# A change to a kernel

A Trainium2 kernel in raw Bass. Each change is traced through the code before it is run; then its result is given, and at the end why.

## The inputs

From the reference program:

~~~python
D_MODEL = 2048
BATCH = 1
SEQ = 256
DEPTH = 1
CHUNK = 64
N_META = 16
LEFT_PAD = CHUNK - N_META
Q_BLOCK = 128
MLA_HEADS = 16
Q_LORA = 512
KV_LORA = 512
QK_NOPE = 128
QK_ROPE = 64
V_HEAD = 128
MLA_WIDTH = MLA_HEADS * V_HEAD
MLA_SCALE = (QK_NOPE + QK_ROPE) ** -0.5
RET_HEADS = 8
RET_DK = 256
RET_DV = 256
RET_WIDTH = RET_HEADS * RET_DV
ROPE_BASE = 10000.0
IN_SIZES = (Q_LORA, KV_LORA, QK_ROPE, RET_HEADS * RET_DK, RET_HEADS * RET_DK, RET_WIDTH, RET_WIDTH, D_MODEL, D_MODEL)
IN_WIDTH = sum(IN_SIZES)
N_GROUPS = 4
EXPERTS_PER_GROUP = 8
N_EXPERTS = N_GROUPS * EXPERTS_PER_GROUP
TOP_K = 2
D_FF_EXPERT = 512
MOE_BLOCK = 128
ALPHA = (2.0 * DEPTH) ** 0.25
BETA = (8.0 * DEPTH) ** -0.25
LN_EPS = 1e-5
kernel_name = 'hybrid_mla_retention_hmoe_deepnorm'
_drawn_inputs = setup_inputs
def setup_inputs(seed: int = 0) -> dict:
    key = jax.random.key(seed)
    ks = jax.random.split(key, 24)
    f32 = jnp.float32
    def nrm(k, shape, scale):
        return jax.random.normal(k, shape, f32) * scale
    return {
        'x': nrm(ks[0], (BATCH, SEQ, D_MODEL), 1.0),
        'meta': nrm(ks[1], (N_META, D_MODEL), 1.0),
        'ln_in_g': 1.0 + nrm(ks[2], (D_MODEL,), 0.02),
        'ln_in_b': nrm(ks[3], (D_MODEL,), 0.02),
        'w_in': nrm(ks[4], (DEPTH, D_MODEL, IN_WIDTH), D_MODEL ** -0.5),
        'w_uq': nrm(ks[5], (DEPTH, Q_LORA, MLA_HEADS * (QK_NOPE + QK_ROPE)), Q_LORA ** -0.5),
        'w_ukv': nrm(ks[6], (DEPTH, KV_LORA, MLA_HEADS * (QK_NOPE + V_HEAD)), KV_LORA ** -0.5),
        'cq_g': 1.0 + nrm(ks[7], (DEPTH, Q_LORA), 0.02),
        'ckv_g': 1.0 + nrm(ks[8], (DEPTH, KV_LORA), 0.02),
        'ret_gn_g': 1.0 + nrm(ks[9], (DEPTH, RET_WIDTH), 0.02),
        'w_pa': nrm(ks[10], (DEPTH, MLA_WIDTH, D_MODEL), BETA * MLA_WIDTH ** -0.5),
        'w_pb': nrm(ks[11], (DEPTH, RET_WIDTH, D_MODEL), BETA * RET_WIDTH ** -0.5),
        'w_out': nrm(ks[12], (DEPTH, D_MODEL, D_MODEL), BETA * D_MODEL ** -0.5),
        'ln1_g': 1.0 + nrm(ks[13], (DEPTH, D_MODEL), 0.02),
        'ln1_b': nrm(ks[14], (DEPTH, D_MODEL), 0.02),
        'w_group': nrm(ks[15], (DEPTH, D_MODEL, N_GROUPS), D_MODEL ** -0.5),
        'b_group': nrm(ks[16], (DEPTH, N_GROUPS), 0.01),
        'w_expert': nrm(ks[17], (DEPTH, D_MODEL, N_EXPERTS), D_MODEL ** -0.5),
        'b_expert': nrm(ks[18], (DEPTH, N_EXPERTS), 0.01),
        'w1': nrm(ks[19], (DEPTH, N_EXPERTS, D_MODEL, D_FF_EXPERT), D_MODEL ** -0.5),
        'w3': nrm(ks[20], (DEPTH, N_EXPERTS, D_MODEL, D_FF_EXPERT), D_MODEL ** -0.5),
        'w2': nrm(ks[21], (DEPTH, N_EXPERTS, D_FF_EXPERT, D_MODEL), BETA * D_FF_EXPERT ** -0.5),
        'ln2_g': 1.0 + nrm(ks[22], (DEPTH, D_MODEL), 0.02),
        'ln2_b': nrm(ks[23], (DEPTH, D_MODEL), 0.02),
    }
def setup_inputs(seed=0):
    import zlib
    import numpy as np
    out = dict(_drawn_inputs(seed))
    spreads = {}
    factors = {'w_uq': 2.671,
     'cq_g': 8.0,
     'ckv_g': 8.0,
     'ret_gn_g': 32.166,
     'b_expert': 16.603,
     'ln2_g': 22.495,
     'ln2_b': 22.981,
     'b_group': 40.806}
    for name, (base, spread) in spreads.items():
        noise = np.random.default_rng([zlib.crc32(name.encode()), seed]).standard_normal(out[name].shape)
        drawn = base * np.exp(spread * noise) if base else spread * noise
        out[name] = __import__('jax').numpy.asarray(drawn.astype(out[name].dtype))
    for name, factor in factors.items():
        out[name] = (out[name] * factor).astype(out[name].dtype)
    return out
~~~

## The kernel

This version passes the check below. Parts that the changes do not touch are left out, as marked.

~~~python
from contextlib import ExitStack
import concourse.bass as bass
from concourse import mybir
F32 = mybir.dt.float32
F32R = mybir.dt.float32r
I32 = mybir.dt.int32
U32 = mybir.dt.uint32
ALU = mybir.AluOpType
ACT = mybir.ActivationFunctionType
AXX = mybir.AxisListType.X
P = 128
D_MODEL = 2048
KD = D_MODEL // P
N_META = 16
SEQ = 256
TT = SEQ // P
LT = N_META + SEQ
# ... lines 18 to 20 left out
H_MLA, NOPE, ROPE, VH = 16, 128, 64, 128
RANK = 512
KR = RANK // P
MLA_SCALE = (NOPE + ROPE) ** -0.5
MLA_PAIRS = H_MLA // 2
H_RET, DK = 8, 256
RET_PAIRS = H_RET // 2
C_CQ, C_CKV, C_KR = 0, 512, 1024
# ... lines 29 to 38 left out
U = 2048
# ... lines 40 to 42 left out
N_CKV = 0
N_CQ = N_CKV + 4
N_KR = N_CQ + 4
N_KV = N_KR + 1
N_Q = N_KV + MLA_PAIRS
# ... lines 48 to 53 left out
def need(eng, sem, value):
    if not isinstance(value, int) or value > 0:
        eng.wait_ge(sem, value)
class Chain:
    def __init__(self, eng, sem):
        self.eng, self.sem, self.count, self.shift = eng, sem, 0, 0
    def after(self, ins):
        ins.then_inc(self.sem, 1)
# ... lines 62 to 68 left out
def moe_trunk(nc, ins, out):
# ... lines 70 to 78 left out
    def sem(name):
        return ctx.enter_context(nc.semaphore(name))
    with ctx:
        raw1 = place("raw1", [P, RING1, U], 0)
        wl = place("wl", [P, RING1, U], 0, F32R)
        wh = place("wh", [P, RING1, U], 65536, F32R)
# ... lines 85 to 107 left out
        SEEN = [(t, slice(64 * c, 64 * (c + 1)), KT0 * t, KT0 * t + (KT0, KT1)[t] - 64 * (1 - c))
# ... lines 109 to 115 left out
        cos_a = place("cos_a", [P, LT], 201728)
        sin_a = place("sin_a", [P, LT], 202816)
# ... lines 118 to 134 left out
        ident = place("ident", [P, P], K0)
        rot = place("rot", [P, P], K0 + 512)
        ones = place("ones", [P, P], K0 + 1024)
        cos_b = place("cos_b", [P, LT], K0 + 1536)
        sin_b = place("sin_b", [P, LT], K0 + 2624)
        kr = place("kr", [P, 2, LT], K0 + 3712)
        lngb = place("lngb", [P, 2, KD], K0 + 6336)
        lng, lnb = lngb[:, 0, :], lngb[:, 1, :]
        cg = place("cg", [P, 2, KR], K0 + 6464)
        gng = place("gng", [P, KD], K0 + 6496)
# ... lines 145 to 152 left out
        gap = place("gap", [P, 1], K0 + 7072 + 512)
        grow = place("grow", [2 * KD, P], K0 + 7072)
        nmu0 = place("nmu0", [P, TT], K0 + 7776)
        negm = place("negm", [P, TT + 1], K0 + 7872)
        nmr = place("nmr", [P, TT + 1], K0 + 7904)
        rs0 = place("rs0", [P, TT], K0 + 7840)
# ... lines 159 to 165 stand in the diff
        s_wh = sem("s_wh")
        s_wl = sem("s_wl")
        s_wused = sem("s_wused")
        s_half = sem("s_half")
        s_var = sem("s_var")
# ... lines 171 to 190 left out
        s_gc0 = sem("s_gc0")
# ... lines 192 to 222 left out
        s_mth = sem("s_mth")
        s_mtl = sem("s_mtl")
        w_in, w_uq, w_ukv = ins["w_in"][0], ins["w_uq"][0], ins["w_ukv"][0]
        w_pa, w_pb, w_out = ins["w_pa"][0], ins["w_pb"][0], ins["w_out"][0]
        def rows(w, u, c0, width=512):
# ... lines 228 to 240 stand in the diff
        SCRATCH_ROWS = 2 * SEQ
        OUTSIDE = 4 * SCRATCH_ROWS
        raw2 = place("raw2", [P, RING2, U], 0)
        wl2 = place("wl2", [P, RING2, U], 0, F32R)
        wh2 = place("wh2", [P, HELD, U], 65536, F32R)
# ... lines 246 to 287 left out
        before = place("before", [P, P], K0 + 3072)
# ... lines 289 to 366 left out
        def sync_experts(sp):
            def load(turn, x, src):
                n = 24 * turn + x if isinstance(turn, int) else None
                if n is not None and n < RING2:
                    if n < 4:
                        sp.wait_ge(s_ob, 2 * RET_PAIRS + 1)
                    else:
                        sp.wait_ge(s_wused, N_UNITS)
                else:
                    if n == RING2:
                        sp.wait_ge(s_h1, TT)
                        sp.wait_ge(s_lg, 1)
                        sp.dma_start(ln2g[:, :], ins["ln2_g"].broadcast_to([P, D_MODEL])).then_inc(s_ln2, 16)
                    done(sp, turn, x - RING2)
                sp.dma_start(unit_view(raw2, slot2(x)) if len(src.shape) == 3 else raw2[:, slot2(x), :],
                             src).then_inc(s_raw2[slot2(x)], 16)
# ... lines 383 to 412 left out
            sp.dma_start(ln2b[:, :], ins["ln2_b"].broadcast_to([P, D_MODEL])).then_inc(s_ln2b, 16)
# ... lines 414 to 419 left out
        def stage_constants(pool):
            pool.wait_ge(s_m, 9)
            for dst, src in ((ln1g[:, :], ins["ln1_g"].broadcast_to([P, D_MODEL])),
# ... lines 423 to 429 left out
                pool.dma_start(dst, src).then_inc(s_c2, 16)
# ... lines 431 to 454 left out
        def scalar_experts(act):
            def hi(turn, x):
                if x % 24 in XR:
                    return
                act.wait_ge(s_raw2[slot2(x)], landed2(turn, x))
                if isinstance(turn, int) and 24 * turn + x < HELD:
                    act.wait_ge(s_wused, N_UNITS)
                else:
                    done(act, turn, x - HELD)
                nc.scalar.activation(wh2[:, x % HELD, :], raw2[:, slot2(x), :], ACT.Copy).then_inc(s_wh2, 1)
            def gathered(g, par, q, bank=None):
                act.wait_ge(s_gt, 8 * g + q + 1)
                nc.scalar.activation(xg[:, par, 2 * q:2 * q + 2, :, :],
                                     ps[:, bank or 7 - q % 2, :].rearrange("p (k a c) -> p k a c", k=2, a=2),
                                     ACT.Copy).then_inc(s_xg, 1)
            def copy_up(turn, x, j, v):
                done(act, turn, x)
                need(act, s_hm, j)
                nc.scalar.activation(ab[:, v, :], ps[:, v, :], ACT.Copy).then_inc((s_ac, s_bc)[v], 1)
# ... lines 474 to 476 left out
            def outputs(turn, x, j, par, before_):
                done(act, turn, x)
                need(act, s_scat[par], 16 * before_)
                nc.scalar.activation(yall[0:SLOTS, par, :].rearrange("p (b c) -> p b c", b=4), ps[0:SLOTS, 2:6, :],
                                     ACT.Copy, scale=wsc[0:SLOTS, par:par + 1]).then_inc(s_yc, 1)
# ... lines 482 to 518 left out
            def weights_exp():
                for n in range(2):
                    act.wait_ge(s_r1, n + 1)
                    dst = eg if n == 0 else ex
                    nc.scalar.activation(dst[:, :, :], dst[:, :, :], ACT.Exp).then_inc(s_r2, 1)
            hi(0, 0)
            hi(0, 1)
            for t in range(TT):
                act.wait_ge(s_h1, t + 1)
                nc.scalar.activation(xh1[:, t, :, :], mrg[:, t, :].rearrange("q (p k) -> q k p", k=KD),
                                     ACT.Copy).then_inc(s_xh1, 1)
# ... lines 530 to 544 left out
        def vector_experts(dve, own):
# ... lines 546 to 560 left out
            def stream_rest(t):
                dve.wait_ge(s_xh1, t + 1)
                nc.vector.tensor_tensor(xl1[:, t, :, :], mrg[:, t, :].rearrange("q (p k) -> q k p", k=KD),
                                        xh1[:, t, :, :].bitcast(F32), ALU.subtract).then_inc(s_xl1, 1)
            def lo(turn, x):
                if x % 24 in XR:
                    return
                dve.wait_ge(s_wh2, split_units(turn, x) + 1)
                nc.vector.tensor_tensor(wl2[:, slot2(x), :], raw2[:, slot2(x), :], wh2[:, x % HELD, :].bitcast(F32),
                                        ALU.subtract).then_inc(s_wl2, 1)
# ... lines 571 to 621 left out
            def combine_weights():
                own.after(nc.vector.tensor_reduce(rs[:, 2:4], gl, AXX, ALU.max))
                nc.vector.tensor_tensor(eg[:, :, :], gl, b3(rs[:, 2:4], G), ALU.subtract).then_inc(s_r1, 1)
# ... lines 625 to 630 left out
                nc.vector.tensor_tensor(ex[:, :, 1], rs[:, 12:14], rs[:, 14:16], ALU.subtract).then_inc(s_r1, 1)
# ... lines 632 to 661 left out
            def hidden(j, par, before_):
# ... lines 663 to 675 left out
                nc.vector.tensor_tensor(hx[:, :, SLOTS:2 * SLOTS], hv[:, :, :], hx[:, :, 0:SLOTS].bitcast(F32),
                                        ALU.subtract).then_inc(s_hxl, 1)
# ... lines 678 to 764 left out
        def tensor_experts(pe, turn_stream, logits):
# ... lines 766 to 799 left out
            def unit(turn, x, pairs_, start, stop):
# ... lines 801 to 806 left out
                for i, (o, s, c) in enumerate(pairs_):
                    st, sp_ = (start and (i == 0 or not one)), (stop and (i == 3 or not one))
                    if raw:
                        m = nc.tensor.matmul(o, s.bitcast(F32), raw2[:, slot2(x), c:c + 512], start=st, stop=sp_,
                                             skip_group_check=True)
                    else:
                        nc.tensor.matmul(o, s, wh2[:, x % HELD, c:c + 512], start=st, stop=False, skip_group_check=True)
                        m = nc.tensor.matmul(o, s, wl2[:, slot2(x), c:c + 512], start=False, stop=sp_,
                                             skip_group_check=True)
# ... lines 816 to 821 left out
            def mix(turn, j, a, *waits):
# ... lines 823 to 832 left out
                for t in range(TT):
                    m = nc.tensor.matmul(ps[:, 7, 0:2], pd[:, t, a, :], wdc[:, t, a, :], start=t == 0, stop=t == 1,
                                         skip_group_check=True)
                m.then_inc(s_hm, 1)
            def pair(turn, par, first=False, early=False):
                for x in body(first):
# ... lines 839 to 854 left out
                    if early and k == 8:
                        pe.wait_ge(s_mxr, 1)
                        nc.tensor.transpose(ps[0:1, 5, 0:P], rs[:, 18:19], ident[:, :]).then_inc(s_mxt, 1)
# ... lines 858 to 862 left out
                    if k == 8:
                        need(pe, s_bc, j)
                    if k == 12:
                        pe.wait_ge(s_ac, j + 1)
                    if k == 16:
                        pe.wait_ge(s_hxl, j + 1)
                        need(pe, s_ye[1], turn)
# ... lines 870 to 913 left out
            more = pe.value_load(nxi[0:1, 0:1], min_val=0, max_val=ROUNDS - 1)
            with pe.If(more > 0):
                with pe.Fori(0, more) as r:
                    one_round(PAIRS * (r + 1))
        block = ctx.enter_context(nc.Block())
        def unit_width(n):
            return 384 if N_Q <= n < N_GA else 512
        def more_loads(n):
            split = {N_KR: 1, **{N_Q + g: 2 for g in range(MLA_PAIRS)}}
            return sum(m for x, m in split.items() if x <= n and x % RING1 == n % RING1)
        @block.sync
        def _(sp):
            def load(n, turn, dst, src):
                need(sp, s_wused, n - RING1 + 1 + 4 * turn if n >= RING1 or not isinstance(turn, int) or turn else 0)
                sp.dma_start(dst, src).then_inc(s_raw[n % RING1], 16)
            def job(n, turn, w, c0):
                for u in range(4):
                    load(n + u, turn, unit_view(raw1, (n + u) % RING1), rows(w, u, c0))
# ... lines 932 to 938 stand in the diff
            need(sp, s_wused, N_KR - RING1 + 1)
            kr_dst = raw1[:, N_KR % RING1, :].rearrange("p (k n) -> p k n", k=KD)
            kr_src = w_in[:, C_KR:C_KR + ROPE].rearrange("(k p) n -> p k n", p=P)
            sp.dma_start(kr_dst[:, :, 0:ROPE], kr_src).then_inc(s_raw[N_KR % RING1], 16)
            sp.dma_start(kr_dst[:, :, ROPE:2 * ROPE], kr_src).then_inc(s_raw[N_KR % RING1], 16)
            for g in range(MLA_PAIRS):
                load(N_KV + g, 0, unit_view(raw1, (N_KV + g) % RING1), rows(w_ukv, 0, 512 * g))
            for g in range(MLA_PAIRS):
                n = N_Q + g
                sp.wait_ge(s_wused, n - RING1 + 1)
                dst = unit_view(raw1, n % RING1, 384)
                src = rows(w_uq, 0, 384 * g, 384)
                head = NOPE + ROPE
                for to, at, width in ((0, 0, head), (head + ROPE, head, NOPE), (head, head + NOPE, ROPE)):
                    sp.dma_start(dst[:, :, to:to + width], src[:, :, at:at + width]).then_inc(s_raw[n % RING1], 16)
            with sp.Fori(1, 4 + 1) as i:
                job(N_GA, i - 1, w_in, C_GA + 512 * i - 512)
            with sp.Fori(1, 4 + 1) as i:
                job(N_PA, i - 1, w_pa, 512 * i - 512)
            sp.wait_ge(s_oa, H_MLA + 1)
            sp.dma_start(decay[:, :, :], ins["decay"]).then_inc(s_dec, 16)
            sp.dma_start(decay_m[:, :, :], ins["decay_m"]).then_inc(s_dec, 16)
            with sp.Fori(1, RET_PAIRS + 1) as i:
                for j, c in enumerate((C_RK, C_RQ, C_RV, C_RG)):
                    job(N_RET + 4 * j, 4 * (i - 1), w_in, c + 512 * i - 512)
            with sp.Fori(1, 4 + 1) as i:
                job(N_GB, 2 * (i - 1), w_in, C_GB + 512 * i - 512)
                job(N_GB + 4, 2 * (i - 1), w_pb, 512 * i - 512)
            sp.wait_ge(s_wused, N_GB + 28)
            sp.wait_ge(s_gst, 16)
            for j in range(4):
                c = slice(512 * j, 512 * (j + 1))
                sp.dma_start(xr[:, :, c], ins["x"][0, :, c].rearrange("(t p) n -> p t n", p=P)).then_inc(s_rx[j], 16)
                for v in range(2):
                    sp.dma_start(gr[:, v, c], gscr[v:v + 1, c].broadcast_to([P, 512])).then_inc(s_rx[j], 16)
                job(N_OUT, j, w_out, 512 * j)
            sync_experts(sp)
        @block.scalar
        def _(act):
            def hi(n, turn=0):
                landed = 16 * (n // RING1 + 1 + turn + more_loads(n))
                act.wait_ge(s_raw[n % RING1], landed)
                need(act, s_wused, n - RING1 + 1 + 4 * turn if n >= RING1 else 0)
                c = 4 * unit_width(n)
                nc.scalar.activation(wh[:, n % RING1, 0:c], raw1[:, n % RING1, 0:c], ACT.Copy).then_inc(s_wh, 1)
            def affine(b):
                act.wait_ge(s_tr, b + 1)
                need(act, s_hl, b - 3)
                nc.scalar.activation(ht_tmp[:, b % 4, :], ps[:, b % 4, 0:LT], ACT.Identity, bias=lnb[:, b:b + 1],
                                     scale=lng[:, b:b + 1]).then_inc(s_hv, 1)
            def latents(j, last):
                act.wait_ge(s_wused, last + 1)
                b = LAT_BANK[j]
                c = LAT_C0[j]
                nc.scalar.activation(clat[:, j, :, c:LT], ps[:, b:b + 4, c:LT], ACT.Copy)
# ... lines 994 to 998 left out
            def latent_hi(j, count):
                act.wait_ge(s_cn, KR * count)
                c = LAT_C0[j]
                nc.scalar.activation((cqh, ckh)[j][:, :, c:LT], csq[:, j, :, c:LT], ACT.Copy).then_inc(s_ch, 1)
            def key_copy(g):
                act.wait_ge(s_wused, N_KV + g + 1)
                b = 4 * (g % 2)
                nc.scalar.activation(kn[:, 2 * g:2 * g + 2, :], ps[:, b:b + 2, 0:LT], ACT.Copy).then_inc(s_kc, 1)
            def query_copy(g):
                act.wait_ge(s_wused, N_Q + g + 1)
                b = 2 * (g % 4)
                nc.scalar.activation(qro[:, 2 * g + 1, :], ps[:, b + 1, 0:SEQ], ACT.Copy).then_inc(s_qc, 1)
                nc.scalar.activation(qn[:, 2 * g:2 * g + 2, :], ps[:, b, :].rearrange("p (a q) -> p a q", a=2),
                                     ACT.Copy).then_inc(s_qc, 1)
            def softmax(h):
                act.wait_ge(s_mx, h + 1)
                need(act, s_pt, h - 1)
                for t, r, c0, c1 in SEEN:
                    e = nc.scalar.activation(prob[r, h % 2, c0:c1], ps[r, 4 + h % 2, c0:c1], ACT.Exp,
# ... lines 1018 to 1020 left out
            def transposed(h):
                act.wait_ge(s_pt, h + 1)
                need(act, s_pv, h - 1)
                nc.scalar.activation(pt[:, h % 2, :], ps[:, 4 + h % 2, 0:3 * P], ACT.Copy)
                nc.scalar.activation(ptm[0:N_META, h % 2, :], ps[0:N_META, 6 + h % 2, SEQ:2 * SEQ],
                                     ACT.Copy).then_inc(s_ptc, 1)
            def sigmoid_a(c):
                act.wait_ge(s_wused, N_GA + 4 * (c + 1))
                b = 2 * (c % 2)
                nc.scalar.activation(mrg[:, :, 512 * c:512 * (c + 1)], ps[:, b:b + 2, :], ACT.Sigmoid).then_inc(s_g, 1)
            act.wait_ge(s_half, 1)
            nc.scalar.activation(marks[:, 6:7], half[:, 0:1], ACT.Identity).then_inc(s_tab, 1)
# ... lines 1033 to 1046 stand in the diff
                if n == N_CQ + 1:
                    root(1, 1)
                if n == N_KR:
                    latents(0, N_KR - 1)
                if n == N_KV:
                    act.wait_ge(s_wused, N_KR + 1)
                    nc.scalar.activation(krt[:, :], ps[:, 4, 0:LT], ACT.Copy).then_inc(s_krc, 1)
                    root(0, 2)
                if N_KV < n <= N_Q:
# ... lines 1056 to 1062 stand in the diff
                if n == N_CQ + 2:
                    latent_hi(1, 1)
                if n == N_KV + 1:
                    latent_hi(0, 2)
            for i in range(H_MLA + 2):
                if i == 0:
                    query_copy(MLA_PAIRS - 1)
                hi(N_GA + i + 2)
# ... lines 1071 to 1076 left out
            for n in range(N_PA + 2, N_RET):
                hi(n + 2)
            act.wait_ge(s_zero, 1)
            def values(g, x):
                act.wait_ge(s_task, 10 * g + x + 1)
                if x < 2:
                    nc.scalar.activation(vn[:, x, :], ps[:, 6 + x, :], ACT.Copy).then_inc(s_vn, 1)
                else:
                    nc.scalar.activation(vnm[0:N_META, :], ps[0:N_META, 6, :], ACT.Copy).then_inc(s_vn, 1)
            def ret_gate(g):
                act.wait_ge(s_wused, N_RET + 16 * (g + 1))
                nc.scalar.activation(sil[:, :, :], ps[:, 0:2, :], ACT.Sigmoid).then_inc(s_sig, 1)
            def retention(turn, first=False):
                for k in range(16):
                    hi(N_RET + k + 2, 4 * turn)
                    if k == 12:
                        act.wait_ge(s_wused, N_RET + 12 + 16 * turn)
                        act.wait_ge(s_rqr, turn + 1)
                        nc.scalar.activation(vt[:, :, :], ps[:, 2:6, 0:LT], ACT.Copy).then_inc(s_vt, 1)
# ... lines 1096 to 1099 left out
            def gates(turn, first=False):
                for k in range(8):
# ... lines 1102 to 1104 left out
                    hi(N_GB + k + 2, 2 * turn)
                    if k == 4:
                        act.wait_ge(s_wused, N_GB + 4 + 8 * turn)
# ... lines 1108 to 1115 left out
            for b in range(KD):
                act.wait_ge(s_mt, b + 1)
                nc.scalar.activation(oth[:, b, :], ps[:, b % 8, 0:SEQ], ACT.Copy).then_inc(s_mth, 1)
            def turned(j):
                act.wait_ge(s_yt, j + 1)
                act.wait_ge(s_rd, 4)
                nc.scalar.activation(yt[:, 4 * j:4 * j + 4, :],
                                     ps[:, 2 * j:2 * j + 2, :].rearrange("p b (k q) -> p (b k) q", k=2),
                                     ACT.Copy).then_inc(s_ytc, 1)
            for k in range(14):
                hi(N_OUT + k + 2)
            for j in range(4):
                turned(j)
            scalar_experts(act)
        @block.vector
        def _(dve):
            own = Chain(dve, s_dve)
            def lo(n, turn=0):
                dve.wait_ge(s_wh, n + 1 + 4 * turn)
                c = 4 * unit_width(n)
                nc.vector.tensor_tensor(wl[:, n % RING1, 0:c], raw1[:, n % RING1, 0:c],
                                        wh[:, n % RING1, 0:c].bitcast(F32), ALU.subtract).then_inc(s_wl, 1)
# ... lines 1138 to 1149 left out
                nc.vector.tensor_scalar_mul(negm[0:r, t:t + 1], mv[0:r, t, 0:1], -1.0)
                nc.vector.tensor_scalar_add(var[0:r, t:t + 1], mv[0:r, t, 1:2], EPS).then_inc(s_var, 1)
            for tile in tiles:
                moments(*tile)
            dve.wait_ge(s_rstd, 3)
            for c in range(2):
# ... lines 1156 to 1171 stand in the diff
                c = LAT_C0[j]
                nc.vector.tensor_scalar(crs[:, j, c:LT], ps[:, SS_BANK[j], c:LT], 1.0 / RANK, EPS, ALU.mult,
                                        ALU.add).then_inc(s_sv, 1)
            def scale_latents(j, count):
                dve.wait_ge(s_sq, count)
                c = LAT_C0[j]
                own.after(nc.vector.reciprocal(crs[:, j, c:LT], crs[:, j, c:LT]))
                for b in range(KR):
                    nc.vector.scalar_tensor_tensor(csq[:, j, b, c:LT], clat[:, j, b, c:LT], cg[:, j, b:b + 1],
                                                   crs[:, j, c:LT], ALU.mult, ALU.mult).then_inc(s_cn, 1)
            def latent_lo(j, count):
# ... lines 1183 to 1185 left out
                nc.vector.tensor_tensor(l[:, :, c:LT], csq[:, j, :, c:LT], h[:, :, c:LT].bitcast(F32),
                                        ALU.subtract).then_inc(s_cl, 1)
            def rotary_key():
                dve.wait_ge(s_krot, 1)
                own.after(nc.vector.tensor_tensor(krt2[:, :], ps[:, 7, 0:LT], sin_a[:, :], ALU.mult))
                own.after(nc.vector.tensor_tensor(krt[:, :], krt[:, :], cos_a[:, :], ALU.mult))
                for a in range(2):
                    r = slice(ROPE * a, ROPE * (a + 1))
                    k = nc.vector.tensor_tensor(kr[r, a, :], krt[r, :], krt2[r, :], ALU.add)
                k.then_inc(s_kr, 1)
            def value_copy(g):
                dve.wait_ge(s_wused, N_KV + g + 1)
# ... lines 1198 to 1200 left out
            def rotary_queries(g):
                dve.wait_ge(s_rotd, g + 1)
                b = 2 * (g % 4) + 1
                raw, dst = qro[:, 2 * g + 1, :], qro[:, 2 * g, :]
                nc.vector.tensor_tensor(dst, ps[:, b, SEQ:2 * SEQ], sin_a[:, X0:LT], ALU.mult)
                own.after(nc.vector.tensor_tensor(raw, raw, cos_a[:, X0:LT], ALU.mult))
                nc.vector.tensor_tensor(dst, dst, raw, ALU.add).then_inc(s_qr, 1)
            def maxima(h):
                dve.wait_ge(s_sc, h + 1)
                need(dve, s_ex, h - 1)
                for t, r, c0, c1 in SEEN:
                    m = nc.vector.tensor_reduce(amax[r, h % 2, t:t + 1], ps[r, 4 + h % 2, c0:c1], AXX, ALU.max)
                own.after(m)
                nc.vector.tensor_scalar_mul(amax[:, h % 2, :], amax[:, h % 2, :], -MLA_SCALE).then_inc(s_mx, 1)
            def probabilities(h):
                dve.wait_ge(s_ex, h + 1)
                own.after(nc.vector.reciprocal(asum[:, h % 2, :], asum[:, h % 2, :]))
                for t, (c0, c1) in enumerate(((0, KT0), (KT0, KT0 + KT1))):
                    s = nc.vector.tensor_scalar_mul(prob[:, h % 2, c0:c1], prob[:, h % 2, c0:c1],
                                                    asum[:, h % 2, t:t + 1])
                s.then_inc(s_pn, 1)
            def store_head(h):
                dve.wait_ge(s_pv, h + 1)
                src = ps[:, 6 + h % 2, 0:SEQ]
                own.after(nc.vector.tensor_scalar_mul(oth[:, h, :], src, 1.0))
                nc.vector.tensor_tensor(otl[:, h, :], src, oth[:, h, :].bitcast(F32), ALU.subtract).then_inc(s_oa, 1)
            def merge_a(c):
                dve.wait_ge(s_wused, N_PA + 4 * (c + 1))
                dve.wait_ge(s_g, c + 2)
                b, dst = 2 * (c % 2), mrg[:, :, 512 * c:512 * (c + 1)]
                nc.vector.tensor_tensor(dst, ps[:, b:b + 2, :], dst, ALU.mult).then_inc(s_m, 1)
            for n in range(N_GA):
                if n == N_CQ + 1:
# ... lines 1234 to 1237 left out
                if N_KV < n <= N_Q:
                    value_copy(n - N_KV - 1)
                if n >= N_Q + 2:
                    rotary_queries(n - N_Q - 2)
                lo(n + 2)
                if n < 2:
                    for b in range(4 * n + 8, 4 * n + 12):
                        split_input(b)
                if n == 2:
                    nc.vector.tensor_copy(rs0[:, :], rstd[:, 0:TT])
                    nc.vector.tensor_scalar_mul(nmu0[:, :], mv[:, 0:TT, 0], -1.0)
                    nc.vector.memset(kr[:, :, :], 0.0)
                if n == 3:
# ... lines 1251 to 1256 stand in the diff
                    latent_lo(1, 1)
                if n == N_KV:
                    scale_latents(0, 2)
                if n == N_KV + 1:
                    latent_lo(0, 2)
            for i in range(H_MLA + 3):
                if i < 2:
                    rotary_queries(MLA_PAIRS - 2 + i)
                if i >= 3:
                    store_head(i - 3)
                if i < H_MLA + 2:
                    lo(N_GA + i + 2)
# ... lines 1269 to 1273 left out
            for n in range(N_PA + 2, N_RET):
                lo(n + 2)
# ... lines 1276 to 1278 left out
            def merge_b(turn):
                dve.wait_ge(s_wused, N_GB + 8 * (turn + 1))
                dst = mrg[:, :, bass.ds(512 * turn, 512)]
                own.after(nc.vector.tensor_tensor(gtmp[:, :, :], ps[:, 2:4, :], gate[:, :, :], ALU.mult))
                nc.vector.tensor_tensor(dst, dst, gtmp[:, :, :], ALU.add).then_inc(s_m, 1)
            def gates(turn, first=False):
                for k in range(8):
                    lo(N_GB + k + 2, 2 * turn)
# ... lines 1287 to 1291 left out
            def rope(dst, banks, width, c0, done):
                x1, x2 = banks
                cb = cos_b[:, c0:LT].unsqueeze(1).broadcast_to([P, 2, width])
                sb_ = sin_b[:, c0:LT].unsqueeze(1).broadcast_to([P, 2, width])
                ta, tb = rope_t[:, 0, :, 0:width], rope_t[:, 1, :, 0:width]
                nc.vector.tensor_tensor(ta, x2, sb_, ALU.mult)
                own.after(nc.vector.tensor_tensor(dst[:, :, 0, :], x1, cb, ALU.mult))
                nc.vector.tensor_tensor(dst[:, :, 0, :], dst[:, :, 0, :], ta, ALU.subtract)
                nc.vector.tensor_tensor(tb, x1, sb_, ALU.mult)
                own.after(nc.vector.tensor_tensor(dst[:, :, 1, :], x2, cb, ALU.mult))
                nc.vector.tensor_tensor(dst[:, :, 1, :], dst[:, :, 1, :], tb, ALU.add).then_inc(done, 1)
# ... lines 1303 to 1334 left out
            def store_retained(g, a):
# ... lines 1336 to 1343 left out
                nc.vector.tensor_tensor(otl[:, blk, :], obt[:, :, :], oth[:, blk, :].bitcast(F32),
                                        ALU.subtract).then_inc(s_ob, 1)
# ... lines 1346 to 1360 left out
            def retention(turn, first=False):
                for k in range(16):
# ... lines 1363 to 1365 left out
                    if k == 4:
                        dve.wait_ge(s_wused, N_RET + 4 + 16 * turn)
# ... lines 1368 to 1372 left out
                    if k == 8:
                        dve.wait_ge(s_wused, N_RET + 8 + 16 * turn)
# ... lines 1375 to 1387 left out
            for b in range(KD):
                dve.wait_ge(s_mth, b + 1)
                nc.vector.tensor_tensor(otl[:, b, :], ps[:, b % 8, 0:SEQ], oth[:, b, :].bitcast(F32),
                                        ALU.subtract).then_inc(s_mtl, 1)
            def residual(j):
                dve.wait_ge(s_rx[j], 48)
                c = slice(512 * j, 512 * (j + 1))
# ... lines 1395 to 1403 left out
            def copy_out(j):
                dve.wait_ge(s_wused, N_OUT + 4 * (j + 1))
                c = slice(512 * j, 512 * (j + 1))
# ... lines 1407 to 1423 left out
            for k in range(14):
                lo(N_OUT + k + 2)
# ... lines 1426 to 1431 left out
                if k == 6:
                    dve.wait_ge(s_wsp, 1)
                    nc.vector.tensor_copy(wsumb[:, :, :], ps[:, 7, 0:2 * (N_GROUPS + N_EXP)].rearrange(
                        "p (a n) -> p a n", a=2)).then_inc(s_wsc, 1)
            copy_out(3)
# ... lines 1437 to 1452 stand in the diff
                inverse_roots(2 * i + 5, 2, 4)
            stage_constants(pool)
            inverse_roots(2 * RET_PAIRS + 4, 0, 4)
            pool_experts(pool)
# ... lines 1457 to 1465 stand in the diff
                        c = 512 * k + P * b
                        for j, (w, s) in enumerate(((wh, hth), (wh, htl), (wl, hth))):
                            m = nc.tensor.matmul(ps[:, bank, col:col + width], w[:, n % RING1, c:c + P],
# ... lines 1469 to 1475 stand in the diff
                for k in range(4):
                    if k and between:
                        between(4 * u + k - 1)
                    for t in range(TT):
                        c = c0 + P * t
                        for j, (s, w) in enumerate(((sh, wh), (sh, wl), (sl, wh))):
                            m = nc.tensor.matmul(ps[:, bank + t, :], s[:, 4 * u + k, c:c + P],
                                                 w[:, n % RING1, 512 * k:512 * (k + 1)],
                                                 start=u == 0 and k == 0 and j == 0,
                                                 stop=u == 3 and k == 3 and j == 2, skip_group_check=True)
                m.then_inc(s_wused, 1)
            def turn_input(b):
                turn_first(b)
                turn_second(b)
            def turn_first(b):
                need(pe, s_hv, b - 3)
                nc.tensor.transpose(ps[:, b % 4, 0:X0], xme[:, P * b:P * (b + 1)], ident[0:N_META, 0:N_META])
                nc.tensor.transpose(ps[:, b % 4, X0:X1], xin[:, 0, P * b:P * (b + 1)], ident[:, :])
            def turn_second(b):
                pe.wait_ge(s_xn, 1 if b < KD // 2 else 2)
                nc.tensor.transpose(ps[:, b % 4, X1:LT], xin[:, 1, P * b:P * (b + 1)], ident[:, :]).then_inc(s_tr, 1)
            def square_sums(j, count):
                pe.wait_ge(s_lat, count)
                for b in range(KR):
# ... lines 1500 to 1505 stand in the diff
            pe.wait_ge(s_xa, 2)
            for b in range(4):
# ... lines 1508 to 1527 stand in the diff
                                         start=k == 0 and j == 0, stop=k == KD - 1 and j == 2)
            m.then_inc(s_wused, 1)
            square_sums(0, 2)
            pe.wait_ge(s_krc, 1)
            nc.tensor.matmul(ps[:, 7, 0:LT], rot[:, :], krt[:, :], start=True, stop=True).then_inc(s_krot, 1)
            def keys(g):
                n = N_KV + g
                pe.wait_ge(s_wl, n + 1)
                need(pe, s_kc, g - 1)
                if g == 1:
                    pe.wait_ge(s_sv, 2)
                for a in range(2):
                    for k in range(4):
                        c = 512 * k + 256 * a
                        for j, (w, s) in enumerate(((wh, ckh), (wh, ckl), (wl, ckh))):
                            nc.tensor.matmul(ps[:, 4 * (g % 2) + a, 0:LT], w[:, n % RING1, c:c + NOPE], s[:, k, :],
                                             start=k == 0 and j == 0, stop=k == 3 and j == 2)
            def values(g):
                n, bank = N_KV + g, 4 * (g % 2) + 2
                need(pe, s_vc, g - 1)
                if g == 1:
                    pe.wait_ge(s_kr, 1)
                w4 = [w[:, n % RING1, :].rearrange("p (k a c) -> p k a c", k=4, a=2) for w in (wh, wl)]
                for r, b, col, c, opens in ((P, 0, 0, X0, True), (P, 0, 2 * VH, X1, False), (N_META, 1, 0, 0, True)):
                    for k in range(4):
                        for j, (s, w) in enumerate(((ckh, w4[0]), (ckh, w4[1]), (ckl, w4[0]))):
                            m = nc.tensor.matmul(ps[0:r, bank + b, col:col + 2 * VH], s[:, k, c:c + r],
                                                 w[:, k, :, NOPE:NOPE + VH],
                                                 start=opens and k == 0 and j == 0, stop=k == 3 and j == 2,
                                                 skip_group_check=True)
                m.then_inc(s_wused, 1)
            def queries(g):
                n, bank = N_Q + g, 2 * (g % 4)
                pe.wait_ge(s_wl, n + 1)
                if g < 4:
                    pe.wait_ge(s_kc, MLA_PAIRS - 1 + g // 2)
                    pe.wait_ge(s_vc, MLA_PAIRS - 1 + g // 2)
# ... lines 1565 to 1567 left out
                for b, col, opens, part in ((0, 0, True, 0), (0, SEQ, False, 2), (1, 0, True, 1)):
                    for k in range(4):
                        c = 384 * k + P * part
                        for j, (w, s) in enumerate(((wh, cqh), (wh, cql), (wl, cqh))):
                            m = nc.tensor.matmul(ps[:, bank + b, col:col + SEQ], w[:, n % RING1, c:c + P], s[:, k, X0:LT],
                                                 start=opens and k == 0 and j == 0, stop=k == 3 and j == 2,
                                                 skip_group_check=True)
                m.then_inc(s_wused, 1)
            def rotate(g):
                pe.wait_ge(s_qc, 2 * g + 1)
                nc.tensor.matmul(ps[:, 2 * (g % 4) + 1, SEQ:2 * SEQ], rot[:, :], qro[:, 2 * g + 1, :], start=True,
                                 stop=True, skip_group_check=True).then_inc(s_rotd, 1)
            def attend(h):
                g, a = divmod(h, 2)
                pe.wait_ge(s_qc, 2 * g + 2)
                pe.wait_ge(s_qr, g + 1 if h > 1 else MLA_PAIRS - 1)
                need(pe, s_ptc, h - 1)
                for t, (c0, kt) in enumerate(((0, KT0), (KT0, KT1))):
# ... lines 1586 to 1590 left out
            def turn_probs(h):
                pe.wait_ge(s_pn, h + 1)
                if h < 2:
                    pe.wait_ge(s_qr, MLA_PAIRS)
# ... lines 1595 to 1602 left out
            def weigh(h):
# ... lines 1604 to 1609 left out
                nc.tensor.matmul(o[:, P:SEQ], vx[:, 1, v], pt[:, h % 2, SEQ:3 * P], start=False, stop=True,
                                 skip_group_check=True).then_inc(s_pv, 1)
# ... lines 1612 to 1668 left out
            def ret_values(g, x):
                r, c0, bank = ((P, X0, 6), (P, X1, 7), (N_META, 0, 6))[x]
# ... lines 1671 to 1697 left out
            def retain(g, a):
                pe.wait_ge(s_std, 3 * g + 3)
                v = slice(DK * a, DK * (a + 1))
                for t in range(TT):
                    o = ps[:, 6 + a, DK * t:DK * (t + 1)]
                    nc.tensor.matmul(o, stm[:, a, P * t:P * (t + 1)], vnm[:, v], start=True, stop=False,
                                     skip_group_check=True)
                    m = nc.tensor.matmul(o, st[:, a, P * t:P * (t + 1)], vn[:, 0, v], start=False, stop=t == 0,
                                         skip_group_check=True)
                m = nc.tensor.matmul(o, st[:, a, 2 * P:3 * P], vn[:, 1, v], start=False, stop=True,
                                     skip_group_check=True)
# ... lines 1709 to 1727 left out
            def retention(turn, first=False):
                for k in range(16):
# ... lines 1730 to 1740 left out
                    elif k < 8:
                        t_unit(n, 4 * turn, u, [(0, 0, True), (0, SEQ, False), (1, 0, True), (1, SEQ, False)],
                               c0=X0, width=SEQ)
# ... lines 1744 to 1776 left out
            for j in range(4):
# ... lines 1778 to 1780 left out
                for u in range(4):
                    n = N_OUT + 4 * j + u
                    pe.wait_ge(s_wl, n + 1)
# ... lines 1784 to 1790 left out
                    m.then_inc(s_wused, 1)
# ... lines 1792 to 1799 left out
def tables(np):
# ... lines 1801 to 1808 left out
    out["cos_a"], out["sin_a"] = np.tile(c, (4, 1)), np.tile(s, (4, 1))
    out["cos_b"], out["sin_b"] = angles(DK)
    rot = np.zeros((P, P), f)
# ... lines 1812 to 1857 left out
~~~

## The check

Each version is built for the chip and then run in the instruction-level simulator with its race detector on. The run must end, and the outputs must be finite and agree with the reference within bounds. A version can fail by a data race, a semaphore race, a deadlock, NaN or inf, wrong values, a read of memory that it has not written, or a refusal by the build. The simulator fills memory that was never written with NaN and refuses most reads of bytes that still belong to an earlier tile.

## Change 1, to the kernel above

~~~diff
--- before.py
+++ after.py
@@ -159,7 +159,12 @@
         xr = place("xr", [P, TT, D_MODEL], 98304)
         gr = place("gr", [P, 2, D_MODEL], 114688)
         ps = ctx.enter_context(nc.psum_tensor("ps", [P, 8, 512], F32))
+        s_ident = sem("s_ident")
         s_const = sem("s_const")
+        s_late = sem("s_late")
+        s_first = sem("s_first")
+        s_wh0 = sem("s_wh0")
+        s_wl0 = sem("s_wl0")
         s_x = [sem(f"s_x{t}") for t in range(TT + 1)]
         s_zero = sem("s_zero")
         s_raw = [sem(f"s_raw{i}") for i in range(RING1)]
@@ -228,13 +233,11 @@
             return w[512 * u:512 * (u + 1), bass.ds(c0, width)].rearrange("(k p) n -> p k n", p=P)
         def unit_view(t, slot, width=512):
             return t[:, slot, 0:4 * width].rearrange("p (k n) -> p k n", k=4)
-        CONSTS = [(ident[:, :], ins["ident"]), (lng[:, :], ins["ln_in_g"]),
-                  (lnb[:, :], ins["ln_in_b"]), (ones[:, :], ins["ones"]),
-                  (cg[:, 0, :], ins["cq_g"]), (cg[:, 1, :], ins["ckv_g"]),
-                  (rot[:, :], ins["rot"]), (cos_a[:, :], ins["cos_a"]), (sin_a[:, :], ins["sin_a"]),
-                  (cos_b[:, :], ins["cos_b"]), (sin_b[:, :], ins["sin_b"]),
-                  (gng[:, :], ins["ret_gn_g"])]
-        N_CONST = len(CONSTS)
+        CONSTS = [(lng[:, :], ins["ln_in_g"]), (lnb[:, :], ins["ln_in_b"]), (ones[:, :], ins["ones"])]
+        LATE = [(cg[:, 0, :], ins["cq_g"]), (cg[:, 1, :], ins["ckv_g"]), (rot[:, :], ins["rot"]),
+                (cos_a[:, :], ins["cos_a"]), (sin_a[:, :], ins["sin_a"]), (cos_b[:, :], ins["cos_b"]),
+                (sin_b[:, :], ins["sin_b"]), (gng[:, :], ins["ret_gn_g"])]
+        N_CONST, N_LATE = len(CONSTS), len(LATE)
         XR = (10, 22)
         X_SPLIT = [sum(y not in XR for y in range(x)) for x in range(25)]
         PAIRS = N_EXP // 2
@@ -932,7 +935,11 @@
             sp.dma_start(xme[:, :], ins["meta"]).then_inc(s_x[TT], 16)
             for t in range(TT):
                 sp.dma_start(xin[:, t, :], ins["x"][0, P * t:P * (t + 1), :]).then_inc(s_x[t], 16)
-            job(N_CKV, 0, w_in, C_CKV)
+            for c in range(2):
+                sp.dma_start(unit_view(raw1, 0)[:, 2 * c:2 * c + 2, :],
+                             rows(w_in, 0, C_CKV)[:, 2 * c:2 * c + 2, :]).then_inc((s_first, s_raw[0])[c], 16)
+            for u in range(1, 4):
+                load(N_CKV + u, 0, unit_view(raw1, u), rows(w_in, u, C_CKV))
             sp.wait_ge(s_gc0, 1)
             sp.dma_start(gscr.rearrange("a (k p) -> (a k) p", p=P), grow[:, :]).then_inc(s_gst, 16)
             job(N_CQ, 0, w_in, C_CQ)
@@ -1033,14 +1040,22 @@
             for i, (c, r, x) in enumerate(((TT, N_META, xme[:, :]), (0, P, xin[:, 0, :]))):
                 act.wait_ge(s_nmr, i + 1)
                 nc.scalar.activation(x, x, ACT.Identity, bias=nmr[0:r, c:c + 1], scale=rstd[0:r, c:c + 1]).then_inc(s_xa, 1)
-            hi(0)
             act.wait_ge(s_const, 16 * N_CONST)
             act.wait_ge(s_gt0, 1)
             nc.scalar.activation(grow[:, :], ps[0:2 * KD, 7, 0:P], ACT.Copy).then_inc(s_gc0, 1)
-            for b in range(8):
-                affine(b)
-                if b == 7:
-                    hi(1)
+            for c in range(2):
+                affine(c)
+                act.wait_ge((s_first, s_raw[0])[c], 16)
+                nc.scalar.activation(wh[:, 0, U // 2 * c:U // 2 * (c + 1)], raw1[:, 0, U // 2 * c:U // 2 * (c + 1)],
+                                     ACT.Copy).then_inc((s_wh0, s_wh)[c], 1)
+            affine(2)
+            affine(3)
+            hi(1)
+            affine(4)
+            affine(5)
+            hi(2)
+            affine(6)
+            affine(7)
             for n in range(N_GA):
                 if n == N_CQ:
                     latents(1, N_CQ - 1)
@@ -1056,7 +1071,8 @@
                     key_copy(n - N_KV - 1)
                 if n > N_Q:
                     query_copy(n - N_Q - 1)
-                hi(n + 2)
+                if n:
+                    hi(n + 2)
                 if n < 2:
                     for b in range(4 * n + 8, 4 * n + 12):
                         affine(b)
@@ -1156,16 +1172,21 @@
                 h = slice(D_MODEL // 2 * c, D_MODEL // 2 * (c + 1))
                 nc.vector.tensor_scalar(xin[:, 1, h], xin[:, 1, h], mv[:, 1, 0:1], rstd[:, 1:2], ALU.subtract,
                                         ALU.mult).then_inc(s_xn, 1)
-            lo(0)
             def split_input(b):
                 dve.wait_ge(s_hv, b + 1)
                 nc.vector.tensor_scalar_mul(hth[:, b, :], ht_tmp[:, b % 4, :], 1.0).then_inc(s_hh, 1)
                 dve.wait_ge(s_hh, b + 1)
                 nc.vector.tensor_tensor(htl[:, b, :], ht_tmp[:, b % 4, :], hth[:, b, :].bitcast(F32),
                                         ALU.subtract).then_inc(s_hl, 1)
-            for b in range(8):
+            for c in range(2):
+                split_input(c)
+                h = slice(U // 2 * c, U // 2 * (c + 1))
+                dve.wait_ge((s_wh0, s_wh)[c], 1)
+                nc.vector.tensor_tensor(wl[:, 0, h], raw1[:, 0, h], wh[:, 0, h].bitcast(F32),
+                                        ALU.subtract).then_inc((s_wl0, s_wl)[c], 1)
+            for b in range(2, 8):
                 split_input(b)
-                if b == 7:
+                if b == 4:
                     lo(1)
             def mean_square(j, count):
                 dve.wait_ge(s_ss, count)
@@ -1251,6 +1272,8 @@
                     nc.vector.memset(ptm[:, :, :], 0.0)
                     nc.vector.memset(prob[:, :, :], 0.0)
                     own.after(nc.vector.memset(vm[:, :], 0.0))
+                if n == N_CQ:
+                    dve.wait_ge(s_late, 16 * N_LATE)
                 if n == N_CQ + 1:
                     scale_latents(1, 1)
                 if n == N_CQ + 2:
@@ -1437,16 +1460,22 @@
             vector_experts(dve, own)
         @block.gpsimd
         def _(pool):
+            pool.dma_start(ident[:, :], ins["ident"]).then_inc(s_ident, 16)
             for dst, src in CONSTS:
                 pool.dma_start(dst, src).then_inc(s_const, 16)
             pool.wait_ge(s_half, 1)
             def inverse_roots(count, c0, c1):
                 pool.wait_ge(s_var, count)
                 nc.gpsimd.tensor_tensor(rstd[:, c0:c1], var[:, c0:c1], half[:, c0:c1], ALU.pow).then_inc(s_rstd, 1)
+            def late(c0, c1):
+                for dst, src in LATE[c0:c1]:
+                    pool.dma_start(dst, src).then_inc(s_late, 16)
+            late(0, 2)
             for i, c in enumerate((TT, 0)):
                 inverse_roots(i + 1, c, c + 1)
                 pool.wait_ge(s_rstd, i + 1)
                 nc.gpsimd.tensor_tensor(nmr[:, c:c + 1], negm[:, c:c + 1], rstd[:, c:c + 1], ALU.mult).then_inc(s_nmr, 1)
+                late(3 * i + 2, 3 * i + 5)
             inverse_roots(3, 1, 2)
             with pool.Fori(0, RET_PAIRS) as i:
                 inverse_roots(2 * i + 4, 0, 2)
@@ -1457,9 +1486,14 @@
             inverse_roots(2 * RET_PAIRS + 5, 0, 2)
         @block.tensor
         def _(pe):
-            def t_unit(n, turn, u, banks, c0=0, width=LT, ready=None):
-                need(pe, s_wl, n + 1 + 4 * turn)
+            def t_unit(n, turn, u, banks, c0=0, width=LT, ready=None, turned=None):
+                if ready == 0:
+                    pe.wait_ge(s_wl0, 1)
+                else:
+                    need(pe, s_wl, n + 1 + 4 * turn)
                 for k in range(4):
+                    if ready == 0 and k == 2:
+                        pe.wait_ge(s_wl, 1)
                     if ready is not None:
                         pe.wait_ge(s_hl, ready + k + 1)
                     for b, (bank, col, opens) in enumerate(banks):
@@ -1469,7 +1503,10 @@
                                                  s[:, 4 * u + k, c0:c0 + width],
                                                  start=opens and u == 0 and k == 0 and j == 0,
                                                  stop=u == 3 and k == 3 and j == 2, skip_group_check=True)
-                m.then_inc(s_wused, 1)
+                    if k == 3:
+                        m.then_inc(s_wused, 1)
+                    if turned is not None:
+                        turn_input(turned + k)
             def n_unit(n, turn, u, bank, srcs, c0, between=None):
                 sh, sl = srcs
                 need(pe, s_wl, n + 1 + 4 * turn)
@@ -1500,6 +1537,9 @@
                     m = nc.tensor.matmul(ps[:, SS_BANK[j], LAT_C0[j]:LT], ones[:, :], csq[:, j, b, LAT_C0[j]:LT],
                                          start=b == 0, stop=b == KR - 1)
                 m.then_inc(s_ss, 1)
+            pe.wait_ge(s_ident, 16)
+            for _ in range(40):
+                nc.tensor.matmul(ps[:, 6, 0:P], ident[:, :], ident[:, :], start=True, stop=True, skip_group_check=True)
             pe.wait_ge(s_const, 16 * N_CONST)
             nc.tensor.transpose(ps[0:2 * KD, 7, 0:P], lngb[:, :, :].rearrange("p a k -> p (a k)"),
                                 ident[:, :]).then_inc(s_gt0, 1)
@@ -1508,20 +1548,16 @@
                 turn_first(b)
             for b in range(4):
                 turn_second(b)
-            for b in range(4, 8):
-                turn_input(b)
+            pe.wait_ge(s_gc0, 1)
             for u in range(4):
-                if u == 0:
-                    pe.wait_ge(s_gc0, 1)
-                t_unit(N_CKV + u, 0, u, [(4 + b, 0, True) for b in range(4)], ready=4 * u)
-                if u < 2:
-                    for b in range(4 * u + 8, 4 * u + 12):
-                        turn_input(b)
+                t_unit(N_CKV + u, 0, u, [(4 + b, 0, True) for b in range(4)], ready=4 * u,
+                       turned=4 * u + 4 if u < 3 else None)
             for u in range(4):
                 t_unit(N_CQ + u, 0, u, [(b, X0, True) for b in range(4)], c0=X0, width=SEQ)
                 if u == 0:
                     square_sums(1, 1)
             pe.wait_ge(s_wl, N_KR + 1)
+            pe.wait_ge(s_late, 16 * N_LATE)
             for k in range(KD):
                 for j, (w, s) in enumerate(((wh, hth), (wh, htl), (wl, hth))):
                     m = nc.tensor.matmul(ps[:, 4, 0:LT], w[:, N_KR % RING1, P * k:P * (k + 1)], s[:, k, :],
~~~

### Trace

1. The diff, in order:
   - Semaphores: adds `s_ident`, `s_late`, `s_first`, `s_wh0`, `s_wl0`.
   - Constants: 12 become `ident` on its own, `CONSTS` (3) and `LATE` (8).
   - Sync: unit 0 is loaded in two halves on `s_first` and `s_raw[0]`; units 1 to 3 are loaded by `load`.
   - Scalar: unit 0 is split in halves between `affine` calls, `hi(1)` and `hi(2)` move, and the loop skips `hi` at n=0.
   - Vector: unit 0 is split in halves, `lo(1)` moves to after block 4, and a wait on `s_late` appears at n=4.
   - Pool: loads `ident` first and spreads `late(...)` between the root steps.
   - Tensor: `t_unit` gains `turned` and two waits, 40 matmuls go to bank 6, transposes 4 to 15 move into units 0 to 2, and an `s_late` wait precedes the rotary key unit.

2. Ring size. `landed = 16 * (n // RING1 + 1 + turn...)` stands beside `s_wused` targets that grow by `4 * turn`, so four units make one ring turn and RING1 = 4. A slot is 2048 × 4 = 8192 bytes. `raw1` and `wl` both start at 0, so `wl` overwrites `raw1` in place.

3. Unit 0 halves on DMA. `unit_view(raw1, 0)[:, 2*c:2*c+2, :]` is [P,2,512], columns 0..1023 then 1024..2047, and the source slice has the same shape. Does the slot's count stay right? Half 1 adds 16 to `s_raw[0]` and half 0 adds 16 to `s_first`. Unit 4 adds another 16 to `s_raw[0]`, and `hi(4)` asks for 16 × 2 = 32. The count agrees. Unit 4's load waits for `s_wused` 1, which follows every matmul of unit 0.

4. Unit 0 on Scalar and Vector. Scalar waits `s_first` 16 for c=0 and `s_raw[0]` 16 for c=1, each time writing `wh[:, 0, 1024c:1024(c+1)]` and raising `s_wh0`, then `s_wh`. Vector waits on the same semaphore before subtracting in place. Could Vector overwrite raw bytes that Scalar still reads? Half 0 is written only after Scalar's half 0 instruction completed, and Scalar's half 1 reads other bytes. The in-flight DMA of half 1 is disjoint too. `s_wh` and `s_wl` each get one increment for unit 0, so later `n + 1` counts hold.

5. Unit 0 on Tensor. With `ready == 0` it waits `s_wl0` 1; k=0 and 1 read columns `512*k + P*b`, at most 512+384+127 = 1023, so half 0 only. At k=2 it waits `s_wl` 1, and columns start at 1024. Other latent units have ready 4, 8, 12, and unrelated calls have None, so they take the ordinary wait. Exactly one call takes the special branch.

6. Transposes inside units. `turned` is 4, 8, 12 for u = 0, 1, 2, giving blocks 4..15 once each. `turn_input` is defined later in the same function but called only afterwards. At k=3 `m.then_inc(s_wused, 1)` is attached to the last matmul before the transpose, so `s_wused` rises once per unit.

7. Is there a cycle? Start: blocks 0..3 are transposed up front.
   - Unit 0, k=0 needs `s_hl` 1 and `s_wl0` 1. Scalar runs `affine(0)`, half 0, `affine(1)`, half 1; Vector runs split 0, half 0, split 1, half 1. Neither needs block 4.
   - After k=0, block 4 is transposed with `s_hv` 1.
   - k=3 needs `s_hl` 4: `affine(3)` precedes `hi(1)`, so it is reachable.
   - Unit 1 needs `s_wl` 2: `lo(1)` follows split 4, which needs `affine(4)`, which needs `s_tr` 5, issued after unit 0 k=0. `s_hl` 8 needs `s_tr` 8, issued after unit 0 k=3.
   - Unit 2 needs `s_wl` 3: `lo(2)` at n=0 waits `s_wh` 3, from `hi(2)` after `affine(5)`. `s_hl` 9 needs block 8, transposed in unit 1.
   - Unit 3 needs `s_wl` 4: `lo(3)` at n=1 needs `hi(3)`, which Scalar issues after `affine(11)`; block 11 is transposed at unit 1's k=3. `s_hl` 16 needs block 15, from unit 2's k=3.

   Every wait points to an earlier step. The order of splits is 0, 1, 2, 3 on Scalar and 0, 1, 2, 3 on Vector, with none lost by `if n:`.

8. PSUM during this. Transposes use banks 0..3; block b waits `s_hv` b-3, so `affine(b-4)` has finished reading bank b%4. Latent sums use banks 4..7, opened by `start`. Bank 7's gain transpose is read into `grow`; `pe.wait_ge(s_gc0, 1)` still precedes unit 0. Query-latent units write banks 0..3 afterwards; unit 3 waited `s_hl` 16, so `affine(15)` is complete. The Trainium skill says first_mm clears bits only in the bank it writes, so an interleaved transpose in banks 0..3 leaves the open groups in 4..7 alone.

9. The 40 matmuls. Operands are fp32 `ident`, [P,P], output 128 columns of bank 6. Are the bytes loaded? `s_ident` 16 is waited, and `ident` has its own DMA. Does anything read bank 6 before unit 0 opens it with `start`? The PSUM page says matmuls complete in program order and a `start` clears the bits and overwrites, so the leftovers vanish. No printed reader touches bank 6 in that time.

10. Constants. `CONSTS` holds lng, lnb, ones; 48 is waited by Tensor before transposing `lngb` and by Scalar before `affine`. `ident` is used on Tensor after its own wait. `LATE` has 2 + 3 + 3 = 8 entries: `late(0, 2)`, `late(2, 5)`, `late(5, 8)`, total 128, and waiters ask for the full 128. First readers: `cg` in `scale_latents(1, 1)` at n=5, after Vector's wait at n=4; `cos_a`, `sin_a`, `cos_b`, `sin_b` in later Vector work; `rot` on Tensor after its own wait. Users of `gng` stand in left-out lines of the retention phase; by then Scalar is ordered behind Vector through `s_cn` from n=5 onward.

11. Can Pool stall the late loads? The loads sit among waits for `s_var`, `s_rstd` and `s_half`, all raised by start-up work that needs none of the late constants. The added waits close no loop.

12. Reuse of the input tiles. The memsets at n=2 and n=3 on Vector come after `split_input(15)`, which follows `s_tr` 16. Even if those buffers overlay `xin`, its last transposes are complete. Moving `hi(2)` two blocks earlier adds no overlap hazard with `xin`, since `xin` was still being read at its old place too.

13. Weighing. The riskiest new access is Tensor's read of half of slot 0 while the other half is still being split; `s_wl0` with the k=2 wait on `s_wl` closes it. The remaining exposure is a left-out reader of a late constant, or the semaphore total, whose lines are not printed. The forecast is that the version passes.

Verdict before the run: it passes the check (chance of passing: 93 in 100).

### Result

The version passed the check. It also gave the right result on a Trainium2 chip.

## Why change 1 passed

A near version failed with a semaphore race:

~~~text
SemaphoreRace: Activation (I-1153) waits for semaphore $109 s_raw0 >= 16, which can be met by SP (I-181) (incremented it to 16) and also by SP (I-182) (incremented it to 32): on hardware the wait may pass after either.
~~~

From that version to this one:

~~~diff
--- before.py
+++ after.py
@@ -163,4 +163,5 @@
         s_const = sem("s_const")
         s_late = sem("s_late")
+        s_first = sem("s_first")
         s_wh0 = sem("s_wh0")
         s_wl0 = sem("s_wl0")
@@ -922,5 +923,5 @@
             return 384 if N_Q <= n < N_GA else 512
         def more_loads(n):
-            split = {N_CKV: 1, N_KR: 1, **{N_Q + g: 2 for g in range(MLA_PAIRS)}}
+            split = {N_KR: 1, **{N_Q + g: 2 for g in range(MLA_PAIRS)}}
             return sum(m for x, m in split.items() if x <= n and x % RING1 == n % RING1)
         @block.sync
@@ -937,5 +938,5 @@
             for c in range(2):
                 sp.dma_start(unit_view(raw1, 0)[:, 2 * c:2 * c + 2, :],
-                             rows(w_in, 0, C_CKV)[:, 2 * c:2 * c + 2, :]).then_inc(s_raw[0], 16)
+                             rows(w_in, 0, C_CKV)[:, 2 * c:2 * c + 2, :]).then_inc((s_first, s_raw[0])[c], 16)
             for u in range(1, 4):
                 load(N_CKV + u, 0, unit_view(raw1, u), rows(w_in, u, C_CKV))
@@ -1045,5 +1046,5 @@
             for c in range(2):
                 affine(c)
-                act.wait_ge(s_raw[0], 16 * (c + 1))
+                act.wait_ge((s_first, s_raw[0])[c], 16)
                 nc.scalar.activation(wh[:, 0, U // 2 * c:U // 2 * (c + 1)], raw1[:, 0, U // 2 * c:U // 2 * (c + 1)],
                                      ACT.Copy).then_inc((s_wh0, s_wh)[c], 1)
~~~

The easiest place to break was the split load of unit 0. Both halves are in flight together, issued back to back with no wait between. Scalar converts half 0 before it asks for half 1, so it needs to know which half has landed.

`.then_inc((s_first, s_raw[0])[c], 16)` gives each half its own semaphore, and `act.wait_ge((s_first, s_raw[0])[c], 16)` reads them the same way. Only half 0 can meet `s_first` 16. Only half 1 can meet `s_raw[0]` 16, since unit 4's load waits for `s_wused` 1.

In the near version both halves raised `s_raw[0]`, and the wait was `16 * (c + 1)`. The message says Activation (I-1153) waits for `s_raw0 >= 16`, which SP (I-181) or SP (I-182) can meet. Those are likely the two half loads, and the wait is that of c=0.

The rule comes from the message and from the Trainium skill's DMA page: up to 16 engines finish independently, so two transfers sharing a semaphore can fill a partial count before the first has landed. The extra landing `N_CKV: 1` goes from `more_loads` too, so `hi(4)` waits for 32, which is half 1 plus unit 4.

The trace in hindsight. The forecast was right. Step 3 decided it: it put the halves on `s_first` and `s_raw[0]` and recounted 32 for `hi(4)`. It checked totals but did not name the danger of two loads in flight on one semaphore, and step 13 ranked the `s_wl0` split as riskiest instead.

Step 10 is false in "through `s_cn` from n=5 onward": Vector raises `s_cn` at n=5, but Scalar first waits on it in `latent_hi(1, 1)` at n = N_CQ + 2 = 6.

Step 10 on readers of `gng` and step 11 on what raises `s_var` and `s_half` rested partly on left-out lines. The pass settles the doubt about late constants for the simulated check, and the chip run gave the right result.

To carry over. When one load is split so that a consumer can start on the first part, check for each intermediate wait that every increment of its semaphore which it does not count is ordered after the wait or after the increments it counts. Then recount every later wait on the old semaphore.
